# A change to a kernel

A Trainium2 kernel in Tile for eight cores. Each change is traced through the code before it is run; then its result is given, and at the end why.

## The inputs

From the reference program:

~~~python
D_MODEL = 2048
BATCH = 1
SEQ = 256
DEPTH = 2
CHUNK = 64
QBLOCK = 128
N_MIXERS = 2
N_SB_LAYERS = (DEPTH + 1) // 2
N_ML_LAYERS = DEPTH // 2
EPS = 1e-6
SB_HEADS = 16
SB_HEAD_DIM = D_MODEL // SB_HEADS
SB_WIDTH = SB_HEADS * SB_HEAD_DIM
ML_HEADS = 8
ML_QK_DIM = (D_MODEL // 2) // ML_HEADS
ML_V_DIM = D_MODEL // ML_HEADS
ML_QK_WIDTH = ML_HEADS * ML_QK_DIM
ML_V_WIDTH = ML_HEADS * ML_V_DIM
ML_IN_WIDTH = 2 * ML_QK_WIDTH + 2 * ML_V_WIDTH + 2 * ML_HEADS
N_GROUPS = 4
EXPERTS_PER_GROUP = 8
N_EXPERTS = N_GROUPS * EXPERTS_PER_GROUP
TOP_K = 2
EXPERT_FF = D_MODEL // 8
kernel_name = "hybrid_stickbreaking_mlstm_hmoe"
_drawn_inputs = setup_float32
def setup_float32(seed: int = 0) -> dict:
    key = jax.random.key(0)
    ks = jax.random.split(key, 20)
    f32 = jnp.float32
    nrm = lambda k, shape, scale: jax.random.normal(k, shape, f32) * scale
    x = nrm(ks[0], (BATCH, SEQ, D_MODEL), 1.0)
    norm_mix = 1.0 + nrm(ks[1], (DEPTH, D_MODEL), 0.01)
    norm_ffn = 1.0 + nrm(ks[2], (DEPTH, D_MODEL), 0.01)
    norm_final = 1.0 + nrm(ks[3], (D_MODEL,), 0.01)
    sb_w_in = nrm(ks[4], (N_SB_LAYERS, D_MODEL, 3 * SB_WIDTH), D_MODEL ** -0.5)
    sb_w_out = nrm(ks[5], (N_SB_LAYERS, SB_WIDTH, D_MODEL), SB_WIDTH ** -0.5)
    ml_w_in = nrm(ks[6], (N_ML_LAYERS, D_MODEL, ML_IN_WIDTH), D_MODEL ** -0.5)
    ml_b_i = nrm(ks[7], (N_ML_LAYERS, ML_HEADS), 0.1)
    ml_b_f = jnp.linspace(3.0, 6.0, ML_HEADS, dtype=f32)[None, :] + nrm(ks[8], (N_ML_LAYERS, ML_HEADS), 0.1)
    ml_g_head = 1.0 + nrm(ks[9], (N_ML_LAYERS, ML_V_WIDTH), 0.01)
    ml_w_out = nrm(ks[10], (N_ML_LAYERS, ML_V_WIDTH, D_MODEL), ML_V_WIDTH ** -0.5)
    moe_w_group = nrm(ks[11], (DEPTH, D_MODEL, N_GROUPS), D_MODEL ** -0.5)
    moe_b_group = nrm(ks[12], (DEPTH, N_GROUPS), 0.01)
    moe_w_expert = nrm(ks[13], (DEPTH, D_MODEL, N_EXPERTS), D_MODEL ** -0.5)
    moe_b_expert = nrm(ks[14], (DEPTH, N_EXPERTS), 0.01)
    moe_w1 = nrm(ks[15], (DEPTH, N_EXPERTS, D_MODEL, EXPERT_FF), D_MODEL ** -0.5)
    moe_w3 = nrm(ks[16], (DEPTH, N_EXPERTS, D_MODEL, EXPERT_FF), D_MODEL ** -0.5)
    moe_w2 = nrm(ks[17], (DEPTH, N_EXPERTS, EXPERT_FF, D_MODEL), EXPERT_FF ** -0.5)
    return {"x": x, "norm_mix": norm_mix, "norm_ffn": norm_ffn, "norm_final": norm_final,
            "sb_w_in": sb_w_in, "sb_w_out": sb_w_out,
            "ml_w_in": ml_w_in, "ml_b_i": ml_b_i, "ml_b_f": ml_b_f, "ml_g_head": ml_g_head,
            "ml_w_out": ml_w_out,
            "moe_w_group": moe_w_group, "moe_b_group": moe_b_group,
            "moe_w_expert": moe_w_expert, "moe_b_expert": moe_b_expert,
            "moe_w1": moe_w1, "moe_w3": moe_w3, "moe_w2": moe_w2}
def setup_float32(seed=0):
    import zlib
    import numpy as np
    out = dict(_drawn_inputs(seed))
    spreads = {}
    factors = {'norm_final': 34.599,
     'ml_b_i': 64.0,
     'ml_g_head': 13.208,
     'moe_b_group': 2.768,
     'moe_b_expert': 2.706}
    for name, (base, spread) in spreads.items():
        noise = np.random.default_rng([zlib.crc32(name.encode()), seed]).standard_normal(out[name].shape)
        drawn = base * np.exp(spread * noise) if base else spread * noise
        out[name] = __import__('jax').numpy.asarray(drawn.astype(out[name].dtype))
    for name, factor in factors.items():
        out[name] = (out[name] * factor).astype(out[name].dtype)
    return out
def setup_inputs():
    return {k: jnp.asarray(v).astype(jnp.bfloat16) for k, v in setup_float32(0).items()}
~~~

## The kernel

This version passes the check below. Parts that the changes do not touch are left out, as marked.

~~~python
from concourse import mybir
import concourse.bass as bass
from concourse.libnrt import PhysicalAddress, get_dma_mask_from_physical
BF = mybir.dt.bfloat16
F32 = mybir.dt.float32
I32 = mybir.dt.int32
AF = mybir.ActivationFunctionType
ALU = mybir.AluOpType
AX = mybir.AxisListType
GROUPS = [list(range(8))]
EPS = 1e-6
D = 2048
INFLIGHT = 0.875
CAP = 32
def input_shard_spec():
    c = ("core_a", "core_b", "hbm")
    return {
        "sb_w_out": (None, None, c),
        "ml_w_out": (None, None, c),
        "moe_w1": (None, c, None, None),
        "moe_w3": (None, c, None, None),
        "moe_w2": (None, c, None, None),
        "moe_w_group": (None, c, None),
        "moe_w_expert": (None, c, None),
    }
def kernel(tc, ins, outs):
    nc = tc.nc
    with ExitStack() as es:
        es.enter_context(nc.allow_low_precision(reason="bf16 operands"))
        _body(tc, nc, ins, outs, es)
from contextlib import ExitStack
def _body(tc, nc, ins, outs, es):
    consts = es.enter_context(tc.sbuf_pool(name="consts", bufs=1))
    wp = es.enter_context(tc.sbuf_pool(name="wp", bufs=1))
    act = es.enter_context(tc.sbuf_pool(name="act", bufs=1))
    tmp = es.enter_context(tc.sbuf_pool(name="tmp", bufs=1))
    pp = es.enter_context(tc.psum_pool(name="pp", bufs=5))
    ps = es.enter_context(tc.psum_pool(name="ps", bufs=3))
    spid = nc.sync.partition_id()
    vpid = nc.vector.partition_id()
    def big(dt=F32):
        return pp.tile([128, 512 if dt == F32 else 1024], dt, name="big", tag="big")
    def small(dt=F32):
        return ps.tile([128, 512 if dt == F32 else 1024], dt, name="small", tag="small")
    def exchange(*items):
        with tc.collective(replica_groups=GROUPS, shared_outs=[i[0] for i in items], sems=len(items)) as cc:
            ns = [cc.remote_dma_broadcast_einops(o, i, remote_sem=r, sizes={"p": 16} if "h" in pat else None, **{kind: pat}) for (o, i, kind, pat), r in zip(items, cc.sems)]
            for it, r, n in zip(items, cc.sems, ns):
                cc.wait_inc(r, n, acquire=[it[0]])
    NOSYNC = mybir.DependencyInfo(mybir.DependencyClass.NoSync, mybir.DependencyReason.SCHED_ONLY)
    SYNC = mybir.DependencyInfo(mybir.DependencyClass.Sync, mybir.DependencyReason.DATA)
    LNEXP = "natural_log_exp_and_others"
    def lnexp_after(prev):
        p = nc.scalar.preload_act_table_set(LNEXP)
        if prev is not None:
            tc.add_manual_dep(p.ins, prev.ins.name, NOSYNC, reason="table order")
    chain = []
    def wdma(out, in_, mb=0.25, free=False):
        halves = [(out, in_)]
        if not free:
            n = out.shape[1] // 2
            mb /= 2
            halves = [(out[:, :n], in_[:, :n]), (out[:, n:], in_[:, n:])]
        for o, i in halves:
            d = nc.sync.dma_start(out=o, in_=i)
            left = (INFLIGHT if sum(c[1] for c in chain) > 6 else 1.0) - mb
            if not free:
                for p, pmb in reversed(chain):
                    left -= pmb
                    if left < -0.01:
                        tc.add_manual_dep(d.ins, p.ins.name, SYNC, reason="dma pacing")
                        break
            chain.append((d, mb))
    vec0 = consts.tile([32, 128], BF, name="vec0")
    nc.scalar.dma_start(out=vec0[:], in_=ins["norm_mix"].rearrange("l (j p) -> (l j) p", p=128))
    x_in = ins["x"][0]
    xn = act.tile([128, 2, D], BF, name="xn", tag="xn")
    xv = x_in.rearrange("(a p) d -> p a d", p=128)
    for h in range(2):
        wdma(xn[:, :, 1024 * h : 1024 * h + 1024], xv[:, :, 1024 * h : 1024 * h + 1024], 0.5, True)
    vecs = consts.tile([64, 128], BF, name="vecs")
    nc.scalar.dma_start(out=vecs[0:32, :], in_=ins["norm_ffn"].rearrange("l (j p) -> (l j) p", p=128))
    nc.scalar.dma_start(out=vecs[32:48, :], in_=ins["norm_final"].rearrange("(j p) -> j p", p=128))
    nc.scalar.dma_start(out=vecs[48:64, :], in_=ins["ml_g_head"][0].rearrange("(j p) -> j p", p=128))
    xown = act.tile([128, 2, 256], BF, name="xown")
    wq = wp.tile([128, 16, 768], BF, name="wq", tag="wq")
    wqs = ins["sb_w_in"][0].rearrange("(j p) c -> p j c", p=128)
    for s in range(3):
        for h in range(2):
            wdma(wq[:, 8 * h : 8 * h + 8, 256 * s : 256 * s + 256], wqs[:, 8 * h : 8 * h + 8, bass.ds(spid * 256 + 2048 * s, 256)], 0.5, True)
    gfb = consts.tile([128, 256], BF, name="gfb")
    wo = []
    def load_wo(i):
        w = ins["sb_w_out" if i == 0 else "ml_w_out"][0].rearrange("(j p) c -> p j c", p=128)
        wo.append(wp.tile([128, 16, 256], BF, name=f"wo{i}", tag="wo"))
        for h in range(4):
            wdma(wo[i][:, 4 * h : 4 * h + 4, :], w[:, 4 * h : 4 * h + 4, :])
    def load_moe(l):
        w13 = [wp.tile([128, 4, 4, 512], BF, name=f"w13_{q}") for q in range(4)]
        w2 = [wp.tile([128, 8, 512], BF, name=f"w2_{q}") for q in range(4)]
        for q in range(4):
            for u, nm in enumerate(("moe_w1", "moe_w3")):
                for e in range(4):
                    wdma(
                        w13[q][:, e, :, 256 * u : 256 * u + 256],
                        ins[nm][l, e, 512 * q : 512 * q + 512, :].rearrange("(j p) f -> p j f", p=128),
                    )
        for e in range(4):
            for q in range(4):
                wdma(w2[q][:, 2 * e : 2 * e + 2, :], ins["moe_w2"][l, e, :, 512 * q : 512 * q + 512].rearrange("(a p) d -> p a d", p=128))
        return w13, w2
    wifb = consts.tile([128, 2, 16], BF, name="wifb")
    nc.sync.dma_start(out=wifb[:], in_=ins["ml_w_in"][0][bass.ds(spid * 256, 256), 6144:6160].rearrange("(a p) c -> p a c", p=128))
    row = consts.tile([1, 344], BF, name="row")
    nc.sync.dma_start(out=row[:, 88:344], in_=ins["norm_final"][bass.ds(spid * 256, 256)].rearrange("(o c) -> o c", o=1))
    load_wo(0)
    moe_w = load_moe(0)
    wm = wp.tile([128, 16, 768], BF, name="wm", tag="wq")
    wms = ins["ml_w_in"][0].rearrange("(j p) c -> p j c", p=128)
    for h in range(4):
        hs = slice(4 * h, 4 * h + 4)
        wdma(wm[:, hs, 0:256], wms[:, hs, bass.ds(spid * 128 + spid % 2 * 896, 256)])
    for u in range(2):
        for h in range(4):
            hs = slice(4 * h, 4 * h + 4)
            wdma(wm[:, hs, 256 + 256 * u : 512 + 256 * u], wms[:, hs, bass.ds(spid * 256 + 2048 + 2048 * u, 256)])
    lnexp_after(None)
    identf = consts.tile([128, 128], F32, name="identf")
    nc.gpsimd.memset(identf[:], 0.0)
    nc.gpsimd.affine_select(out=identf[:], in_=identf[:], pattern=[[-1, 128]], compare_op=ALU.not_equal, fill=1.0, base=0, channel_multiplier=1)
    ident = consts.tile([128, 128], BF, name="ident")
    nc.vector.tensor_copy(ident[:], identf[:])
    gT = consts.tile([128, 6, 16], F32, name="gT")
    onesb = consts.tile([128, 128], BF, name="onesb")
    nc.vector.memset(onesb[:], 1.0)
    mbias = consts.tile([128, 128], BF, name="mbias")
    nc.gpsimd.memset(mbias[:], 0.0)
    nc.gpsimd.affine_select(out=mbias[:], in_=mbias[:], pattern=[[1, 128]], compare_op=ALU.is_gt, fill=-1e30, base=0, channel_multiplier=-1)
    uincl = consts.tile([128, 128], F32, name="uincl")
    nc.gpsimd.memset(uincl[:], 1.0)
    nc.gpsimd.affine_select(out=uincl[:], in_=uincl[:], pattern=[[1, 128]], compare_op=ALU.is_ge, fill=0.0, base=0, channel_multiplier=-1)
    nrev = consts.tile([128, 128], F32, name="nrev")
    nc.gpsimd.memset(nrev[:], -1.0)
    nc.gpsimd.affine_select(out=nrev[:], in_=nrev[:], pattern=[[-1, 128]], compare_op=ALU.is_ge, fill=0.0, base=0, channel_multiplier=1)
    epsb = consts.tile([128, 1], F32, name="epsb")
    nc.vector.memset(epsb[:], EPS)
    onesf = consts.tile([128, 128], F32, name="onesf")
    nc.vector.memset(onesf[:], 1.0)
    nonesf = consts.tile([128, 128], F32, name="nonesf")
    nc.vector.memset(nonesf[:], -1.0)
    oneb = consts.tile([128, 1], BF, name="oneb")
    nc.vector.memset(oneb[:], 1.0)
    ustr = consts.tile([128, 128], BF, name="ustr")
    nc.gpsimd.memset(ustr[:], 1.0)
    nc.gpsimd.affine_select(out=ustr[:], in_=ustr[:], pattern=[[1, 128]], compare_op=ALU.is_gt, fill=0.0, base=0, channel_multiplier=-1)
    iota1 = consts.tile([128, 32], BF, name="iota1")
    nc.gpsimd.iota(iota1[:], pattern=[[1, 32]], base=1, channel_multiplier=0, allow_small_or_imprecise_dtypes=True)
    rep = consts.tile([32, 4, 8, 16], BF, name="rep")
    nc.gpsimd.memset(rep[:], 0.0)
    nc.gpsimd.affine_select(out=rep[:], in_=rep[:], pattern=[[-1, 4], [-4, 8], [0, 16]], compare_op=ALU.not_equal, fill=1.0, base=0, channel_multiplier=1)
    sl_i = consts.tile([128, 1], I32, name="sl_i")
    nc.gpsimd.iota(sl_i[:], pattern=[[0, 1]], base=0, channel_multiplier=1)
    nc.vector.tensor_single_scalar(sl_i[:], sl_i[:], 15, op=ALU.bitwise_and)
    sidl = consts.tile([128, 2], F32, name="sidl")
    for h in range(2):
        nc.vector.tensor_scalar(sidl[:, h : h + 1], sl_i[:], 1.0 + 16 * h, None, ALU.add)
    cbias = consts.tile([128, 128], BF, name="cbias")
    nc.gpsimd.memset(cbias[:], 0.0)
    nc.gpsimd.affine_select(out=cbias[:], in_=cbias[:], pattern=[[1, 128]], compare_op=ALU.is_ge, fill=1e30, base=0, channel_multiplier=-1)
    wrb = consts.tile([128, 2, 2, 36], BF, name="wrb")
# ... lines 171 to 178 left out
    rbb = consts.tile([128, 2, 36], BF, name="rbb")
    mlb = consts.tile([128, 2, 8], BF, name="mlb")
    def rstd_of(ssq, n, name):
        v = tmp.tile([128, 2], F32, name="rv")
        nc.scalar.activation(v[:], ssq, AF.Ln, scale=1.0 / n, bias=epsb[:])
        r = act.tile([128, 2], F32, name=name)
        nc.scalar.activation(r[:], v[:], AF.Exp, scale=-0.5)
        return r
    E = mybir.EngineType
    es.enter_context(tc.manual_schedule(engines={E.PE, E.DVE, E.Activation}))
    mm = lambda o, l, r, st=False: nc.tensor.matmul(o, lhsT=l, rhs=r, start=st, stop=True, skip_group_check=True)
    def warm(n, after=None):
        pt = small()
        for i in range(n):
            d = nc.tensor.matmul(pt[:].rearrange("p (a b) -> p a b", a=4), lhsT=ident[:], rhs=onesb[:].unsqueeze(1).to_broadcast([128, 4, 128]), start=True, stop=True)
            if after is not None and i == 0:
                tc.add_manual_dep(d.ins, after.ins.name, SYNC, reason="clock")
    def gains(dst, v, n):
        pt = small(BF)
        nc.tensor.transpose(pt[:, 0:n], v[:], ident[0:n, 0:n])
        nc.vector.tensor_copy(dst, pt[:, 0:n].rearrange("p (a b) -> p a b", b=16))
    warm(6)
    gains(gT[:, 0:2, :], vec0, 32)
    ssq0 = act.tile([128, 2, 2], F32, name="ssq0")
    junk = act.tile([128, 1024], BF, name="junk", tag="C")
    hT = act.tile([128, 16, 256], BF, name="hT")
    lo = act.tile([128, 16, 256], BF, name="lo", tag="lo")
    tps = []
    for q in range(4):
# ... lines 208 to 212 left out
        if q % 2 == 0:
            nc.vector.tensor_tensor(hT[:, 4 * q : 4 * q + 4, :], tp[:].rearrange("p (k t) -> p k t", k=4), gT[:, 0, 4 * q : 4 * q + 4].unsqueeze(2).to_broadcast([128, 4, 256]), ALU.mult)
        else:
            for k in range(4):
                nc.scalar.activation(hT[:, 4 * q + k, :], tp[:, 256 * k : 256 * k + 256], AF.Copy, scale=gT[:, 0, 4 * q + k : 4 * q + k + 1])
    for h in range(2):
        for a in range(2):
            nc.scalar.activation(junk[:], xn[:, a, 1024 * h : 1024 * h + 1024], AF.Square, accum_out=ssq0[:, a, h : h + 1])
    for j in range(16):
        nc.vector.scalar_tensor_tensor(lo[:, j, :], tps[j // 4][:, 256 * (j % 4) : 256 * (j % 4) + 256], gT[:, 0, j : j + 1], hT[:, j, :], ALU.mult, ALU.subtract)
    ss0 = act.tile([128, 2], F32, name="ss0")
    nc.vector.tensor_tensor(ss0[:], ssq0[:, :, 0], ssq0[:, :, 1], ALU.add)
    rs0 = rstd_of(ss0[:], D, "rs0")
    rB = act.tile([128, 1, 256], F32, name="rB", tag="pay")
    def proj_t(pt, s, half):
        for h in range(2):
            for j in range(8 * half, 8 * half + 8):
                nc.tensor.matmul(pt[:, 256 * h : 256 * h + 256], lhsT=wq[:, j, 256 * s + 128 * h : 256 * s + 128 * h + 128], rhs=hT[:, j, :], start=(j + h == 0), stop=(j == 15), skip_group_check=True)
    qT = act.tile([128, 2, 256], BF, name="qT")
    kT = act.tile([128, 2, 256], BF, name="kT")
# ... lines 233 to 245 left out
    vN = act.tile([128, 2, 256], F32, name="vN", tag="n2")
    pv0 = [big(), None]
    def proj_v0(a, u):
        for j in range(16):
            nc.tensor.matmul(pv0[a][:, 0:256], lhsT=(hT, lo)[u][:, j, 128 * a : 128 * a + 128], rhs=wq[:, j, 512:768], start=(u + j == 0), stop=(u + j == 16))
    proj_v0(0, 0)
    gains(gT[:, 2:6, :], vecs, 64)
# ... lines 253 to 262 left out
    for h in range(2):
        az = act.tile([128, 384], F32, name=f"az{h}", tag=("gB", "x2T")[h])
        nc.scalar.activation(az[:], zs[h][:, 0:384], AF.Abs)
        nc.scalar.activation(az[:], az[:], AF.Exp, scale=-1.0)
        nc.scalar.activation(az[:], az[:], AF.Ln, bias=1.0)
        sp = act.tile([128, 384], F32, name=f"sp{h}", tag=("xg", "r1")[h])
        nc.vector.scalar_tensor_tensor(sp[:], zs[h][:, 0:384], 0.0, az[:], ALU.max, ALU.add)
        sps.append(sp)
    nc.scalar.activation(vN[:, 0, :], pv0[0][:, 0:256], AF.Copy, scale=rs0[:, 0:1])
    gown = consts.tile([128, 6, 2], F32, name="gown")
    nc.vector.tensor_copy(gown[:], gT[:, :, bass.ds(vpid * 2, 2)])
    nc.vector.tensor_copy(xown[:], xn[:, :, bass.ds(vpid * 256, 256)])
    def suffix(h):
        z, sp = zs[h], sps[h]
        mm(z[:, 0:256], nrev[:], sp[:, 0:256])
        mm(z[:, 128:256], nonesf[:], sp[:, 256:384])
        mm(z[:, 256:384], nrev[:], sp[:, 256:384])
        A = act.tile([128, 384], F32, name=f"A{h}", tag=("gB", "x2T")[h])
        nc.scalar.activation(A[:], z[:, 0:384], AF.Exp)
        return A
    A = [suffix(0)]
# ... lines 284 to 288 left out
    proj_v0(1, 1)
    nc.scalar.activation(vN[:, 1, :], pv0[1][:, 0:256], AF.Copy, scale=rs0[:, 1:2])
    mm(po0[1][:, 0:256], vN[:, 0, 128:256], A[1][:, 0:256], True)
    oT = act.tile([128, 2, 256], BF, name="oT")
# ... lines 293 to 301 left out
    mlbo = consts.tile([128, 2, 1], F32, name="mlbo")
    nc.vector.tensor_copy(mlbo[:], mlb[:, :, bass.ds(vpid, 1)])
    wr = consts.tile([128, 2, 2, 36], F32, name="wr")
    wif = consts.tile([128, 2, 16], F32, name="wif")
    for dt in range(2):
        for l in range(2):
            nc.gpsimd.tensor_scalar(wr[:, l, dt, :], wrb[:, l, dt, :], gown[:, 2 + l, dt : dt + 1], None, ALU.mult)
        nc.gpsimd.tensor_scalar(wif[:, dt, :], wifb[:, dt, :], gown[:, 1, dt : dt + 1], None, ALU.mult)
    def out_proj(l, oT, px):
        gdiag = act.tile([128, 2, 128], F32, name="gdiag")
        for dt in range(2):
            nc.gpsimd.tensor_scalar(gdiag[:, dt, :], identf[:], gown[:, 2 + l, dt : dt + 1], None, ALU.mult)
        oall = act.tile([128, 2, 8, 256], BF, name="oall", tag="lo")
        exchange(*[(oall[:, h, :, 128 * a : 128 * a + 128], oT[:, h, 128 * a : 128 * a + 128], "repeat", "R p t -> S p R t") for h in range(2) for a in range(2)])
        warm(12)
        for h in range(2):
# ... lines 318 to 323 left out
    def gates_of(lg, gm, el, m8):
        gd = tmp.tile([128, 2, 4], F32, name="gd")
        nc.vector.tensor_tensor(gd[:], lg[:, :, 0:4], gm[:].to_broadcast([128, 2, 4]), ALU.subtract)
        ge = tmp.tile([128, 2, 4], F32, name="ge")
        nc.scalar.activation(ge[:], gd[:], AF.Exp)
        ed = tmp.tile([128, 2, 32], F32, name="ed")
        e2 = tmp.tile([128, 2, 1], F32, name="e2")
        gs = tmp.tile([128, 2, 1], F32, name="gs")
        nc.vector.tensor_tensor(ed[:], el[:], m8[:, :, 0:1].to_broadcast([128, 2, 32]), ALU.subtract)
        nc.vector.tensor_tensor(e2[:], m8[:, :, 1:2], m8[:, :, 0:1], ALU.subtract)
        nc.vector.tensor_reduce(gs[:], ge[:], AX.X, ALU.add)
        nc.scalar.activation(ed[:], ed[:], AF.Exp)
        nc.scalar.activation(e2[:], e2[:], AF.Exp)
        dn = tmp.tile([128, 2, 1], F32, name="dn")
        nc.vector.scalar_tensor_tensor(dn[:], e2[:], 1.0, gs[:], ALU.add, ALU.mult)
        nc.vector.reciprocal(dn[:], dn[:])
        gates = act.tile([128, 2, 32], F32, name="gates")
        nc.vector.tensor_tensor(gates[:], ed[:], dn[:].to_broadcast([128, 2, 32]), ALU.mult)
        return gates
    def router(l, px, gdiag, xT, w13, w2):
        sq = act.tile([128, 2, 256], BF, name="sq")
# ... lines 345 to 356 left out
        payL = act.tile([128, 74], F32, name="payL")
        nc.vector.tensor_copy(payL[:], pst[:, 0:74])
        recL = act.tile([128, 8, 74], F32, name="recL")
        exchange((recL[:], payL[:], "repeat", "R p f -> S p R f"))
        for a in range(2):
            for dt in range(2):
                mm(pn[a][:, 128 * dt : 128 * dt + 128], xT[:, dt, 128 * a : 128 * a + 128], gdiag[:, dt, :], dt == 0)
        warm(5)
        ssm = act.tile([128, 2], F32, name="ssm")
        nc.vector.tensor_reduce(ssm[:], recL[:].rearrange("p r (a c) -> p a c r", a=2)[:, :, 36, :], AX.X, ALU.add)
        st = act.tile([128, 2, 37], F32, name="st")
        got = nc.vector.tensor_reduce(st[:].rearrange("p a b -> p (a b)"), recL[:].rearrange("p r c -> p c r"), AX.X, ALU.add)
        warm(6, got)
        rs = rstd_of(ssm[:], D, "rs_moe")
        pay = act.tile([128, 2, 256], BF, name="pay", tag="pay")
        for a in range(2):
            nc.scalar.activation(pay[:, a, :], pn[a][:, 0:256], AF.Copy, scale=rs[:, a : a + 1])
        lg = act.tile([128, 2, 36], F32, name="lg")
        for a in range(2):
            nc.vector.scalar_tensor_tensor(lg[:, a, :], st[:, a, 0:36], rs[:, a : a + 1], rbb[:, l, :], ALU.mult, ALU.add)
        gm = tmp.tile([128, 2, 1], F32, name="gm")
        nc.vector.tensor_reduce(gm[:], lg[:, :, 0:4], AX.X, ALU.max)
        msk = tmp.tile([128, 2, 4], F32, name="msk")
        nc.vector.tensor_tensor(msk[:], lg[:, :, 0:4], gm[:].to_broadcast([128, 2, 4]), ALU.is_lt)
        el = act.tile([128, 2, 32], F32, name="el")
        for a in range(2):
            nc.vector.scalar_tensor_tensor(
                el[:, a, :].rearrange("p (g e) -> p g e", g=4), msk[:, a, :].unsqueeze(2).to_broadcast([128, 4, 8]), -1e30,
                lg[:, a, 4:36].rearrange("p (g e) -> p g e", g=4), ALU.mult, ALU.add)
        m8 = tmp.tile([128, 2, 8], F32, name="m8")
        for a in range(2):
            nc.vector.max(m8[:, a, :], el[:, a, :])
        sel = act.tile([128, 2, 32], BF, name="sel")
# ... lines 390 to 395 left out
        pm1 = act.tile([128, 2, 32], BF, name="pm1")
        nc.vector.scalar_tensor_tensor(pm1[:], ppos[:, 0:64].rearrange("p (a e) -> p a e", a=2), 1.0, sel[:], ALU.add, ALU.mult)
        ptp = small(BF)
        for a in range(2):
# ... lines 400 to 403 left out
        pmT = act.tile([32, 256], BF, name="pmT")
        nc.scalar.activation(pmT[:], ptp[0:32, 0:256], AF.Copy)
        S = act.tile([128, 2, 32, 32], BF, name="S", tag="hT")
        for c, a in ((1, 1), (0, 0), (0, 1), (1, 0)):
            eng, op = (nc.gpsimd, ALU.subtract) if c * a else (nc.vector, ALU.is_equal)
            eng.tensor_tensor(S[:, a, 16 * c : 16 * c + 16], iota1[:].unsqueeze(1).to_broadcast([128, 16, 32]), pm1[:, a, 16 * c : 16 * c + 16].unsqueeze(2).to_broadcast([128, 16, 32]), op)
        cnt = act.tile([1, 1], I32, name="cnt")
        nc.vector.tensor_reduce(cnt[:], pcnt[0:1, 0:32], AX.X, ALU.max)
        nc.vector.tensor_scalar(S[:, 1, 16:32], S[:, 1, 16:32], 0.0, None, ALU.is_equal)
        xd = act.tile([128, 2, 8, 128], BF, name="xd", tag="lo")
        xt = act.tile([128, 2, 8, 128], BF, name="xt", tag="xn")
        for c in range(2):
# ... lines 416 to 420 left out
            nc.vector.tensor_copy(xd[:, 1, 4 * c : 4 * c + 4].rearrange("p r s -> p (r s)"), pts[1][:])
        exchange(*[(xt[:, dt], xd[:, dt], "rearrange", "R p S c -> S p R c") for dt in range(2)])
        _, cv = nc.values_load_multi_w_load_instructions(cnt[:], min_val=0, max_val=256, skip_runtime_bounds_check_because="a count of 0/1 entries over 256 tokens")
        with tc.If(cv[0] > CAP):
            overflow(xT, pay, gates_of(lg, gm, el, m8), pm1, w13, w2)
        prep = []
        for e2 in range(2):
            pt = small() if e2 == 0 else big()
            for e in range(2):
                nc.tensor.matmul(pt[:, 256 * e : 256 * e + 256], lhsT=rep[:, 2 * e2 + e].rearrange("p r s -> p (r s)"), rhs=pmT[:], start=True, stop=True)
            prep.append(pt)
        warm(1)
        sc = act.tile([128, 2, 4, 256], BF, name="sc", tag="sc")
        for e2 in range(2):
            for h in range(2):
                nc.vector.tensor_scalar(sc[:, h, 2 * e2 : 2 * e2 + 2, :].rearrange("p a b -> p (a b)"), prep[e2][:], sidl[:, h : h + 1], None, ALU.is_equal)
        gates = gates_of(lg, gm, el, m8)
        nc.scalar.preload_act_table_set("silu_and_others")
        Sg = act.tile([128, 2, 4, 32], BF, name="Sg")
        for a in range(2):
            nc.vector.tensor_tensor(Sg[:, a], S[:, a, bass.ds(vpid * 4, 4)], gates[:, a, bass.ds(vpid * 4, 4)].unsqueeze(2).to_broadcast([128, 4, 32]), ALU.mult)
        return Sg, sc, xt
    def moe(l, px, gdiag, xT, w13, w2, while_waiting, while_sent):
# ... lines 444 to 449 left out
        si = tmp.tile([128, 256], F32, name="si")
        hid = act.tile([128, 256], BF, name="hid")
        hidT = act.tile([128, 2, 128], BF, name="hidT")
# ... lines 453 to 459 left out
        gsl = act.tile([128, 1], F32, name="gsl")
# ... lines 461 to 467 left out
        par = act.tile([128, 8, 256], BF, name="par", tag="C")
        parf = par[:].rearrange("p a b -> p (a b)")
        prec = act.tile([128, 6, 256], BF, name="prec")
        precl = act.tile([128, 2, 256], BF, name="precl", tag="xown")
        def evac(i, p, col, pt, w):
            if i % 2:
                nc.scalar.activation(parf[p, col : col + w], pt[p, 0:w], AF.Copy, scale=gsl[p, :])
            else:
                nc.vector.tensor_scalar(parf[p, col : col + w], pt[p, 0:w], gsl[p, :], None, ALU.mult)
        p3, p1 = slice(0, 96), slice(96, 128)
        for dc in range(4):
# ... lines 479 to 483 left out
        def last(pt, f, col, w):
            nc.tensor.matmul(pt[p1, 0:w], lhsT=hidT[:, f, 96:128], rhs=w2[col // 512][:, 6 + f, col % 512 : col % 512 + w], start=(f == 0), stop=(f == 1), tile_position=(0, 96))
# ... lines 486 to 496 left out
        pat = "R (h p) S c -> S (R p) h c"
        exchange((prec[:], par[p3], "rearrange", pat), (precl[:], par[p1], "rearrange", pat))
        slots = [prec[:, q] if q < 6 else precl[:, q - 6] for q in range(8)], [sc[:, q % 2, q // 2] for q in range(8)]
        while_sent(*slots)
        wake = tmp.tile([1, 1], F32, name="wake")
        lnexp_after(nc.scalar.activation(wake[:], xT[0:1, 0, 0:1], AF.Square))
        return slots
    def overflow(xT, pay, gates, pm1, w13, w2):
        gov = act.tile([128, 2, 4], F32, name="gov")
        nc.vector.tensor_scalar(gov[:], pm1[:, :, bass.ds(vpid * 4, 4)], CAP + 0.5, None, ALU.is_gt)
        nc.vector.tensor_tensor(gov[:], gov[:], gates[:, :, bass.ds(vpid * 4, 4)], ALU.mult)
        rec = wp.tile([128, 8, 512], BF, name="rec", tag="wo")
        exchange((rec[:], pay[:].rearrange("p a c -> p (a c)"), "repeat", "R p f -> S p R f"))
        xf = act.tile([128, 16, 256], BF, name="xf", tag="lo")
        with tc.For_i(0, 8, 1) as j2:
            pt = small()
            for k in range(2):
# ... lines 514 to 516 left out
        fpar = act.tile([128, 2, 8, 256], BF, name="fpar", tag="lo")
        fh = act.tile([128, 2, 4, 256], BF, name="fh", tag="C")
        with tc.For_i(0, 4, 1) as e:
            for a in range(2):
# ... lines 521 to 523 left out
                sf = tmp.tile([128, 256], F32, name="si")
                nc.scalar.activation(sf[:], pt[:, 0:256], AF.Silu)
                hf = tmp.tile([128, 256], F32, name="jn")
                nc.vector.tensor_tensor(hf[:], pt[:, 256:512], sf[:], ALU.mult)
                hb = tmp.tile([128, 256], BF, name="hb")
                nc.vector.tensor_scalar(hb[:], hf[:], gov[:, a, bass.ds(e, 1)], None, ALU.mult)
                pq = small(BF)
                for f in range(2):
                    nc.tensor.transpose(pq[:, 128 * f : 128 * f + 128], hb[:, 128 * f : 128 * f + 128], ident[:])
                nc.vector.tensor_copy(fh[:, a, bass.ds(e, 1), :].rearrange("p o c -> p (o c)"), pq[:, 0:256])
        with tc.For_i(0, 2, 1) as a:
            for dc in range(4):
                pt = small()
# ... lines 537 to 539 left out
        frec = wp.tile([128, 2, 8, 256], BF, name="frec", tag="wo")
        exchange(*[(frec[:, a], fpar[:, a], "rearrange", "R p S c -> S p R c") for a in range(2)])
        fs = act.tile([128, 512], F32, name="fs", tag="gB")
        for a in range(2):
            nc.vector.tensor_reduce(fs[:, 256 * a : 256 * a + 256], frec[:, a].rearrange("p r c -> p c r"), AX.X, ALU.add)
        for dt in range(2):
            pt = small()
            for a in range(2):
                nc.tensor.transpose(pt[:, 128 * a : 128 * a + 128], fs[:, 256 * a + 128 * dt : 256 * a + 128 * dt + 128], identf[:])
            nc.vector.tensor_tensor(xT[:, dt, :], xT[:, dt, :], pt[:, 0:256], ALU.add)
    px = [big(), big()]
    for dt in range(2):
# ... lines 552 to 554 left out
    x1T = act.tile([128, 2, 256], F32, name="x1T", tag="r1")
    pc = []
    def combine0(prec, sc, qs):
        for dt in range(2):
            for q in qs:
                mm(pc[dt][:, 0:256], prec[q][:, 128 * dt : 128 * dt + 128], sc[q], q == 0)
    def sent0(prec, sc):
        warm(4)
        pc.extend([big(), big()])
        combine0(prec, sc, range(6))
        warm(2)
    prec, sc = moe(0, px, gdiag, x1T, *moe_w, lambda: None, sent0)
    load_wo(1)
    moe_w = load_moe(1)
    x2T = act.tile([128, 2, 256], F32, name="x2T", tag="x2T")
    payA = act.tile([128, 256], BF, name="payA")
    payB = act.tile([128, 256], BF, name="payB")
    payG = act.tile([128, 8, 2, 3], F32, name="payG")
    pays = [payA[:], payB[:]]
    sq = act.tile([128, 2, 256], BF, name="sq")
    pts = []
    combine0(prec, sc, range(6, 8))
    for dt in range(2):
        pt = pc[dt]
        nc.vector.tensor_tensor(x2T[:, dt, :], x1T[:, dt, :], pt[:, 0:256], ALU.add)
        nc.scalar.activation(pays[dt], x2T[:, dt, :], AF.Copy, scale=gown[:, 1, dt : dt + 1])
        nc.vector.tensor_tensor(sq[:, dt, :], x2T[:, dt, :], x2T[:, dt, :], ALU.mult)
    pss = small()
# ... lines 583 to 588 left out
    for a in range(2):
        nc.vector.tensor_copy(payG[:, :, a, 0:2], pssv[:, a, 0:16].rearrange("p (g h) -> p h g", g=2))
    nc.vector.tensor_copy(payG[:, :, :, 2], pssv[:, :, 16].unsqueeze(1).to_broadcast([128, 8, 2]))
    recA = act.tile([128, 8, 256], BF, name="recA", tag="xn")
    recB = act.tile([128, 8, 256], BF, name="recB", tag="hT")
    recG = act.tile([128, 8, 6], F32, name="recG")
    pair = act.tile([128, 2, 256], BF, name="pair", tag="kT")
    snd, rq = pair[:, 0, :], pair[:, 1, :]
    block = ExitStack()
    cc = block.enter_context(tc.collective(replica_groups=GROUPS, shared_outs=[recA[:], recB[:], recG[:], rq], sems=4))
    cc.remote_dma_broadcast_einops(recA[:], payA[:], remote_sem=cc.sems[0], repeat="R p f -> S p R f")
    cc.remote_dma_broadcast_einops(recG[:], payG[:].rearrange("p h a c -> p h (a c)"), remote_sem=cc.sems[1], rearrange="R p S c -> S p R c")
    cc.remote_dma_broadcast_einops(recB[:], payB[:], remote_sem=cc.sems[2], repeat="R p f -> S p R f")
    for o, r in zip((recA, recG, recB), cc.sems):
        cc.wait_inc(r, 16, acquire=[o[:]])
    xg1 = lambda j: recA[:, j // 2, :] if j % 2 == 0 else recB[:, j // 2, :]
    pqk = big()
    pv = big()
    po = [big(), big()]
    mm1 = lambda o, l, r, j, first: nc.tensor.matmul(o, lhsT=l, rhs=r, start=first, stop=(j == 15), skip_group_check=True)
    def proj_qk(u, js):
        for j in js:
            mm1(pqk[:, 256 * u : 256 * u + 256], wm[:, j, 128 * u : 128 * u + 128], xg1(j), j, j + u == 0)
    def proj_v(a, js):
        for j in js:
            mm1(pv[:, 256 * a : 256 * a + 256], xg1(j)[:, 128 * a : 128 * a + 128], wm[:, j, 256:512], j, j + a == 0)
    def proj_o(a, js):
        for j in js:
            mm1(po[a][:, 0:256], xg1(j)[:, 128 * a : 128 * a + 128], wm[:, j, 512:768], j, j == 0)
# ... lines 618 to 624 left out
    st1 = act.tile([128, 2, 3], F32, name="st1")
    nc.vector.tensor_reduce(st1[:].rearrange("p a c -> p (a c)"), recG[:].rearrange("p r c -> p c r"), AX.X, ALU.add)
    rs1 = rstd_of(st1[:, :, 2], D, "rs1")
    ifv = act.tile([128, 2, 2], F32, name="ifv")
    for a in range(2):
        nc.vector.scalar_tensor_tensor(ifv[:, a, :], st1[:, a, 0:2], rs1[:, a : a + 1], mlbo[:].rearrange("p g o -> p (g o)"), ALU.mult, ALU.add)
    lf = act.tile([128, 2], F32, name="lf")
    af = tmp.tile([128, 2], F32, name="af")
    nc.scalar.activation(af[:], ifv[:, :, 1], AF.Abs)
    nc.scalar.activation(af[:], af[:], AF.Exp, scale=-1.0)
    nc.scalar.activation(af[:], af[:], AF.Ln, bias=1.0)
    rsk = act.tile([128, 2], F32, name="rsk")
    nc.vector.tensor_scalar(rsk[:], rs1[:], 128.0**-0.5, None, ALU.mult)
    ir1 = act.tile([128, 2], F32, name="ir1")
    nc.vector.reciprocal(ir1[:], rs1[:])
    nc.vector.scalar_tensor_tensor(lf[:], ifv[:, :, 1], 0.0, af[:], ALU.min, ALU.subtract)
    qk = act.tile([128, 2, 256], BF, name="qk", tag="qT")
    mine, other = vpid % 2, (vpid + 1) % 2
    nc.vector.tensor_copy(snd, pqk[:, bass.ds(other * 256, 256)])
    nc.vector.tensor_copy(qk[:, bass.ds(mine, 1), :].rearrange("p o t -> p (o t)"), pqk[:, bass.ds(mine * 256, 256)])
    for arm in tc.SwitchCoreId([E.Pool], n=128):
        peer = PhysicalAddress.from_phys(arm.pa.phys ^ 1)
        cc.remote_dma(rq, snd, remote_sem=cc.sems[3], pid=peer.pnc, routing_id=peer.rid, dma_engine_mask=get_dma_mask_from_physical(arm.pa.phys, peer.phys))
    cc.wait_inc(cc.sems[3], 16, acquire=[rq])
    block.close()
    pb = small()
    nc.tensor.matmul(pb[:, 0:1], lhsT=uincl[:], rhs=lf[:, 0:1], start=True, stop=True)
    nc.tensor.matmul(pb[:, 1:2], lhsT=uincl[:], rhs=lf[:, 1:2], start=True, stop=False)
    nc.tensor.matmul(pb[:, 1:2], lhsT=onesf[:], rhs=lf[:, 0:1], start=False, stop=True)
    proj_v(1, ev[:4])
    proj_v(0, od[:4])
    bc = act.tile([128, 2], F32, name="bc")
    nc.vector.tensor_copy(bc[:], pb[:, 0:2])
    ac = act.tile([128, 2], F32, name="ac")
    nc.vector.tensor_tensor(ac[:], ifv[:, :, 0], bc[:], ALU.subtract)
    par_ = small()
    for a in range(2):
        nc.tensor.matmul(par_[0:1, 128 * a : 128 * a + 128], lhsT=ac[:, a : a + 1], rhs=identf[:], start=True, stop=True)
    arow = act.tile([1, 256], F32, name="arow")
    nc.vector.tensor_copy(arow[:], par_[0:1, 0:256])
    mrow = act.tile([1, 256], F32, name="mrow")
    nc.vector.tensor_tensor_scan(mrow[:], arow[:], arow[:], 0.0, ALU.max, ALU.max)
    proj_v(1, od[:4])
    proj_v(0, ev[4:])
    proj_v(0, od[4:])
    nc.vector.tensor_copy(qk[:, bass.ds(other, 1), :].rearrange("p o t -> p (o t)"), rq)
    pkq = big()
    mm(pkq[:, 0:256], qk[:, 1, 0:128], qk[:, 0, :], True)
    mm(pkq[:, 256:384], qk[:, 1, 128:256], qk[:, 0, 128:256])
    pm = small()
    mm(pm[:, 0:256], onesf[0:1, :], mrow[:], True)
    mm(pm[:, 256:384], onesf[0:1, :], mrow[:, 128:256])
    mm(pm[:, 0:128], ident[:], cbias[:])
    mm(pm[:, 256:384], ident[:], cbias[:])
    for a in range(2):
        mm(pm[:, 384 + a : 385 + a], mrow[:, 128 * a : 128 * a + 128], onesf[0:1, 0:1])
    proj_v(1, ev[4:])
    proj_v(1, od[4:])
    ex = act.tile([128, 384], F32, name="ex", tag="hid")
    nc.scalar.activation(ex[:, 0:256], pm[:, 0:256], AF.Exp, scale=-1.0, bias=ac[:, 0:1])
    nc.scalar.activation(ex[:, 256:384], pm[:, 256:384], AF.Exp, scale=-1.0, bias=ac[:, 1:2])
    emm = act.tile([128, 2], F32, name="emm")
    nc.vector.tensor_tensor(emm[:], bc[:], pm[:, 384:386], ALU.add)
    nc.scalar.activation(emm[:], emm[:], AF.Exp, scale=-1.0)
    WT = act.tile([128, 384], BF, name="WT")
    nc.vector.scalar_tensor_tensor(WT[:, 0:256], pkq[:, 0:256], rsk[:, 0:1], ex[:, 0:256], ALU.mult, ALU.mult)
    nc.vector.scalar_tensor_tensor(WT[:, 256:384], pkq[:, 256:384], rsk[:, 1:2], ex[:, 256:384], ALU.mult, ALU.mult)
    vx = act.tile([128, 2, 256], BF, name="vx")
    for a in range(2):
        nc.scalar.activation(vx[:, a, :], pv[:, 256 * a : 256 * a + 256], AF.Copy, scale=rs1[:, a : a + 1])
    proj_o(0, ev)
    proj_o(0, od)
    so = act.tile([128, 2, 256], F32, name="so", tag="gB")
    def clamp(a):
        nc.vector.tensor_scalar(so[:, a, :], po[a][:, 0:256], rs1[:, a : a + 1], -80.0, ALU.mult, ALU.max)
    def soexp(a):
        nc.scalar.activation(so[:, a, :], so[:, a, :], AF.Exp, scale=-1.0)
    def soln(a):
        nc.scalar.activation(so[:, a, :], so[:, a, :], AF.Ln, bias=1.0)
    pden = small()
    mm(pden[:, 0:1], WT[:, 0:128], oneb[:], True)
    mm(pden[:, 1:2], WT[:, 128:256], oneb[:])
    mm(pden[:, 1:2], WT[:, 256:384], oneb[:])
    pn = [small(), small()]
    mm(pn[0][:, 0:256], WT[:, 0:128], vx[:, 0, :], True)
    mm(pn[1][:, 0:256], WT[:, 128:256], vx[:, 0, :], True)
    mm(pn[1][:, 0:256], WT[:, 256:384], vx[:, 1, :])
    proj_o(1, ev)
    proj_o(1, od)
    clamp(0)
    nc.vector.tensor_tensor(emm[:], emm[:], ir1[:], ALU.mult)
    soexp(0)
    cd = act.tile([128, 2], F32, name="cd")
    nc.scalar.activation(cd[:], pden[:, 0:2], AF.Abs)
    nc.vector.tensor_tensor(cd[:], cd[:], emm[:], ALU.max)
    nc.vector.reciprocal(cd[:], cd[:])
    cd2 = act.tile([128, 2], F32, name="cd2")
    nc.vector.scalar_tensor_tensor(cd2[:], cd[:], 1.0 / 256, cd[:], ALU.mult, ALU.mult)
    soln(0)
    ssn = tmp.tile([128, 2], F32, name="ssn")
    jn = tmp.tile([128, 256], F32, name="jn")
    nc.scalar.activation(jn[:], pn[0][:, 0:256], AF.Square, accum_out=ssn[:, 0:1])
    soexp(0)
    nc.scalar.activation(jn[:], pn[1][:, 0:256], AF.Square, accum_out=ssn[:, 1:2])
    lcd = act.tile([128, 2], F32, name="lcd")
    nc.scalar.activation(lcd[:], cd[:], AF.Ln)
    nc.vector.tensor_tensor(ssn[:], ssn[:], cd2[:], ALU.mult)
    nc.scalar.activation(ssn[:], ssn[:], AF.Ln, bias=epsb[:])
    for a in range(2):
        nc.scalar.activation(ssn[:, a : a + 1], ssn[:, a : a + 1], AF.Exp, scale=-0.5, bias=lcd[:, a : a + 1])
    clamp(1)
    soexp(1)
    soln(1)
    soexp(1)
    og = act.tile([128, 2, 256], BF, name="og", tag="kT")
    for a in range(2):
        nc.vector.scalar_tensor_tensor(og[:, a, :], pn[a][:, 0:256], ssn[:, a : a + 1], so[:, a, :], ALU.mult, ALU.mult)
    px = [big(), big()]
    for dt in range(2):
        mm(px[dt][:, 0:256], identf[:], x2T[:, dt, :], True)
    tp = [small(BF), small(BF)]
    oT1 = act.tile([128, 2, 256], BF, name="oT")
    for a in range(2):
        for et in range(2):
            nc.tensor.transpose(tp[et][:, 128 * a : 128 * a + 128], og[:, a, 128 * et : 128 * et + 128], ident[:])
    nc.vector.tensor_scalar(oT1[:, 0, :], tp[0][:, 0:256], gown[:, 5, 0:1], None, ALU.mult)
    nc.scalar.activation(oT1[:, 1, :], tp[1][:, 0:256], AF.Copy, scale=gown[:, 5, 1:2])
    gdiag = out_proj(1, oT1, px)
    x3T = act.tile([128, 2, 256], F32, name="x3T", tag="r1")
    p4 = []
    def combine1(prec, sc, qs):
        for a in range(2):
            for q in qs:
                mm(p4[a][:, 0:256], sc[q][:, 128 * a : 128 * a + 128], prec[q])
    def residual():
        p4.extend([big() for a in range(2)])
        for a in range(2):
            for dt in range(2):
                mm(p4[a][:, 128 * dt : 128 * dt + 128], x3T[:, dt, 128 * a : 128 * a + 128], identf[:], dt == 0)
    def sent1(prec, sc):
        combine1(prec, sc, range(6))
    prec, sc = moe(1, px, gdiag, x3T, *moe_w, residual, sent1)
    payf = [act.tile([128, 256], BF, name=f"payf{a}") for a in range(2)]
    recf = act.tile([128, 2, 8, 256], BF, name="recf", tag="hT")
    ssf = act.tile([128, 2, 1], F32, name="ssf")
    rsf = act.tile([128, 2, 8, 1], F32, name="rsf")
    jf = [act.tile([128, 256], BF, name=f"jf{a}", tag=("hid", "kT")[a]) for a in range(2)]
    combine1(prec, sc, range(6, 8))
    square = lambda a: nc.scalar.activation(jf[a][:], p4[a][:, 0:256], AF.Square, accum_out=ssf[:, a, :])
    weigh = lambda a: nc.vector.tensor_tensor(payf[a][:], p4[a][:, 0:256], gfb[:], ALU.mult)
    for a in range(2):
        square(a)
        weigh(1 - a)
    ag = "R p f -> S p R f"
    exchange(*[i for a in range(2) for i in ((rsf[:, a], ssf[:, a], "repeat", ag), (recf[:, 1 - a], payf[1 - a][:], "repeat", ag))])
    ov = outs[0][0].rearrange("(a p) d -> p a d", p=128)
    ob = act.tile([128, 2, 8, 256], BF, name="ob", tag="xn")
    v = [tmp.tile([128, 1], F32, name=f"vf{a}") for a in range(2)]
    for a in range(2):
        nc.vector.tensor_reduce(v[a][:], rsf[:, a], AX.XY, ALU.add)
        nc.scalar.activation(v[a][:], v[a][:], AF.Ln, scale=1.0 / D, bias=epsb[:])
        nc.scalar.activation(v[a][:], v[a][:], AF.Exp, scale=-0.5)
    for a in (1, 0):
        for lo_, n in ((0, 2), (2, 2), (4, 4)) if a == 1 else ((0, 4), (4, 4)):
            nc.vector.tensor_scalar(ob[:, a, lo_ : lo_ + n], recf[:, a, lo_ : lo_ + n], v[a][:], None, ALU.mult)
            nc.sync.dma_start(out=ov[:, a, 256 * lo_ : 256 * (lo_ + n)], in_=ob[:, a, lo_ : lo_ + n].rearrange("p r c -> p (r c)"))
~~~

## The check

Each version is built for the chip and then run in the instruction-level simulator with its race detector on. The run must end, and the outputs must be finite and agree with the reference within bounds. A version can fail by a data race, a semaphore race, a deadlock, NaN or inf, wrong values, a read of memory that it has not written, or a refusal by the build. The simulator fills memory that was never written with NaN and refuses most reads of bytes that still belong to an earlier tile. Tile gives a tile its slot at its first write; tiles of one tag take their slots in the order in which the code first writes them, while other ready work may be reordered; a deadlock over slots is found when the kernel is built.

## Change 1, to the kernel above

~~~diff
--- before.py
+++ after.py
@@ -1,6 +1,6 @@
 from concourse import mybir
 import concourse.bass as bass
-from concourse.libnrt import PhysicalAddress, get_dma_mask_from_physical
+from concourse.libnrt import PhysicalAddress, get_dma_mask_from_physical, logical_to_physical_core_id
 BF = mybir.dt.bfloat16
 F32 = mybir.dt.float32
 I32 = mybir.dt.int32
@@ -36,6 +36,7 @@
     tmp = es.enter_context(tc.sbuf_pool(name="tmp", bufs=1))
     pp = es.enter_context(tc.psum_pool(name="pp", bufs=5))
     ps = es.enter_context(tc.psum_pool(name="ps", bufs=3))
+    pid = nc.partition_id()
     spid = nc.sync.partition_id()
     vpid = nc.vector.partition_id()
     def big(dt=F32):
@@ -765,7 +766,7 @@
         combine1(prec, sc, range(6))
     prec, sc = moe(1, px, gdiag, x3T, *moe_w, residual, sent1)
     payf = [act.tile([128, 256], BF, name=f"payf{a}") for a in range(2)]
-    recf = act.tile([128, 2, 8, 256], BF, name="recf", tag="hT")
+    recf = [act.tile([128, 7, 256], BF, name=f"recf{a}", tag=("hT", "lo")[a]) for a in range(2)]
     ssf = act.tile([128, 2, 1], F32, name="ssf")
     rsf = act.tile([128, 2, 8, 1], F32, name="rsf")
     jf = [act.tile([128, 256], BF, name=f"jf{a}", tag=("hid", "kT")[a]) for a in range(2)]
@@ -774,17 +775,32 @@
     weigh = lambda a: nc.vector.tensor_tensor(payf[a][:], p4[a][:, 0:256], gfb[:], ALU.mult)
     for a in range(2):
         square(a)
-        weigh(1 - a)
-    ag = "R p f -> S p R f"
-    exchange(*[i for a in range(2) for i in ((rsf[:, a], ssf[:, a], "repeat", ag), (recf[:, 1 - a], payf[1 - a][:], "repeat", ag))])
+        weigh(a)
+    with tc.collective(replica_groups=GROUPS, shared_outs=[rsf[:], recf[0][:], recf[1][:]], sems=4) as cc:
+        for a in range(2):
+            n = cc.remote_dma_broadcast_einops(rsf[:, a], ssf[:, a], remote_sem=cc.sems[a], repeat="R p f -> S p R f")
+        for a in range(2):
+            cc.wait_inc(cc.sems[a], n, acquire=[rsf[:, a]])
+        for arm in tc.SwitchCoreId([E.Pool], n=256):
+            me, node = arm.logical % 8, arm.node_id_4
+            phys = [logical_to_physical_core_id(arm.logical - me + r, node) for r in range(8)]
+            masks = [get_dma_mask_from_physical(p, phys[0]) for p in phys]
+            root = PhysicalAddress.from_phys(phys[0], node_id=node)
+            for a in range(2):
+                if me:
+                    cc.remote_dma(recf[a][:, me - 1], payf[a][:], remote_sem=cc.sems[2 + a], pid=root.pnc, routing_id=root.rid, dma_engine_mask=masks[me])
+                else:
+                    cc.wait_inc(cc.sems[2 + a], sum(m.bit_count() for m in masks[1:]), acquire=[recf[a][:]])
     ov = outs[0][0].rearrange("(a p) d -> p a d", p=128)
     ob = act.tile([128, 2, 8, 256], BF, name="ob", tag="xn")
     v = [tmp.tile([128, 1], F32, name=f"vf{a}") for a in range(2)]
-    for a in range(2):
-        nc.vector.tensor_reduce(v[a][:], rsf[:, a], AX.XY, ALU.add)
-        nc.scalar.activation(v[a][:], v[a][:], AF.Ln, scale=1.0 / D, bias=epsb[:])
-        nc.scalar.activation(v[a][:], v[a][:], AF.Exp, scale=-0.5)
-    for a in (1, 0):
-        for lo_, n in ((0, 2), (2, 2), (4, 4)) if a == 1 else ((0, 4), (4, 4)):
-            nc.vector.tensor_scalar(ob[:, a, lo_ : lo_ + n], recf[:, a, lo_ : lo_ + n], v[a][:], None, ALU.mult)
-            nc.sync.dma_start(out=ov[:, a, 256 * lo_ : 256 * (lo_ + n)], in_=ob[:, a, lo_ : lo_ + n].rearrange("p r c -> p (r c)"))
+    with tc.If(pid == 0):
+        for a in range(2):
+            nc.vector.tensor_reduce(v[a][:], rsf[:, a], AX.XY, ALU.add)
+            nc.scalar.activation(v[a][:], v[a][:], AF.Ln, scale=1.0 / D, bias=epsb[:])
+            nc.scalar.activation(v[a][:], v[a][:], AF.Exp, scale=-0.5)
+        for a in range(2):
+            for lo_, n in (0, 1), (1, 3), (4, 4):
+                got = recf[a][:, lo_ - 1 : lo_ - 1 + n] if lo_ else payf[a][:].unsqueeze(1)
+                nc.vector.tensor_scalar(ob[:, a, lo_ : lo_ + n], got, v[a][:], None, ALU.mult)
+                nc.sync.dma_start(out=ov[:, a, 256 * lo_ : 256 * (lo_ + n)], in_=ob[:, a, lo_ : lo_ + n].rearrange("p r c -> p (r c)"))
~~~

### Trace

1. The hunks in order:
   - Import: adds `logical_to_physical_core_id`.
   - Top of `_body`: adds `pid = nc.partition_id()` beside `spid` and `vpid`.
   - `recf`: one `[128, 2, 8, 256]` tile with tag "hT" becomes two `[128, 7, 256]` tiles with tags "hT" and "lo".
   - `weigh(1 - a)` becomes `weigh(a)`, touching the two PSUM banks of `p4`.
   - The final `exchange` becomes an explicit collective with four semaphores. `rsf` is still broadcast, while `payf` goes only to core 0 from arms of `tc.SwitchCoreId([E.Pool], n=256)`.
   - The tail, with its reductions, Ln and Exp, scaling and output DMAs, moves under `tc.If(pid == 0)`. Slot 0 of each row now comes from `payf`.

2. Slots. `recf[0]` and `recf[1]` each take 7 * 256 * 2 = 3584 bytes per partition. Tag "hT" holds `hT` at 16 * 256 * 2 = 8192 bytes, and tag "lo" holds `lo` and `oall` at 8192 bytes. Each tag takes its maximum, so neither slot grows. Space is unaffected.

3. Is a former "lo" tenant still live? The printed order for layer 1 is `oall` in `out_proj(1, ...)`, then `xd` in `router`, then `xf` and `fpar` in `overflow`, then `recf[1]`. `xd` is last read as the source of the exchange that fills `xt`, and `overflow` is called after that exchange in the text. No printed line after `moe(1, ...)` reads any of them. For "hT", `recB` precedes `S` of the second router. `S` is last read by the printed `Sg` product, before `moe` returns. Both new tiles therefore wait only on earlier tenants that finish without them, and no slot cycle appears.

4. `square(0)`, `weigh(0)`, `square(1)`, `weigh(1)`. ScalarE reads `p4[0]` while VectorE may want the same bank. The Trainium skill's PSUM page says that even two reads by different engines on one bank and quadrant collide. Does anything order them? Both go through tile accesses in the same PSUM tile, and Tile serializes same-bank pairs of two engines within a tensor. The old order avoided the stall; the new one pays it, without a collision. Outputs `jf[a]`, `ssf[:, a, :]` and `payf[a]` are disjoint.

5. `rsf` path. Trip a=0 broadcasts `ssf[:, 0]` on `cc.sems[0]`, and trip a=1 broadcasts `ssf[:, 1]` on `cc.sems[1]`. The saved `n` is the second return value. Both transfers have identical shape, dtype and pattern, so that value fits the first as well. Each semaphore has one wait for the full count, and `rsf[:, a]` is acquired after it.

6. Destination indices at core 0. Core me=1 writes `recf[a][:, 0]`, me=4 writes `recf[a][:, 3]`, and me=7 writes `recf[a][:, 6]`. All seven slots are written once each. The readers: `(0, 1)` takes `payf[a][:].unsqueeze(1)` of shape [128, 1, 256]. `(1, 3)` takes `recf[a][:, 0:3]`, cores 1 to 3, and `(4, 4)` takes `recf[a][:, 3:7]`, cores 4 to 7. Output columns start at 0, 256 and 1024, with widths 256, 768 and 1024, covering 2048. Core 0 owns columns 0 to 255, so its `payf` is the right slot 0. No unwritten slot is read and no index leaves its tile.

7. Semaphore counts. A sender passes `masks[me]`, computed from `(phys[me], phys[0])`, the same source-destination order as the pair transfer `(arm.pa.phys, peer.phys)`. The root waits for `sum(m.bit_count() for m in masks[1:])`.
   The passing pair transfer waits for 16 on one `remote_dma`. Does a bit count fit? That constant fits a 16-engine mask with one increment per engine. The DMA page says a semaphore counts participating engines, each posting +1 after its data, but for local HWDGE the issuer fills up to 16. For the remote call with a narrower mask, the Trainium skill does not say. If all masks have 16 bits, both readings give 7 * 16 = 112. If some are narrower, the explicit sum follows the per-engine reading.

8. Seven senders share one semaphore per a. That page warns that intermediate counts identify no particular DMA. Here the only wait is for the sum over all seven, so no subset can meet it. The a=0 and a=1 streams use `sems[2]` and `sems[3]` separately. An early pass could not arise unless the total were short.

9. Is the wait on the right core only? `me = arm.logical % 8` picks the root arm at me=0, and `logical - me + r` rebuilds the group of eight. For core 0, `phys[0]` is its own core. For core 5, `5 - 5 + 0 = 0` gives the same root. Non-root arms send twice without waiting; the root waits on `sems[2]`, then `sems[3]`. Those increments depend only on the senders reaching their arms. Senders reach them after the `rsf` waits, which every core has already supplied by sending first. No cycle follows.

10. Could a remote write land before the root's slot is free? Both `recf` tiles are named in `shared_outs`, as `rq` is in the passing collective, which likewise sends by `remote_dma` inside a Pool switch after broadcasts. The root acquires `recf[a]` in its arm, and the VectorE reads come later in a Tile block on the same tile. Tile generates the edge from the Pool access to the VectorE access. `payf` is written by VectorE before the sends and is never rewritten.

11. The `If`. `pid` is taken on all engines, and the body uses VectorE, ScalarE and SP. `pid == 0` is a runtime comparison of the same kind as `cv[0] > CAP`. Inside, `v[a]` is reduced from `rsf` before Ln and Exp, which use the `natural_log_exp` set preloaded by `lnexp_after` in `moe`. `ob` takes tag "xn", 8192 bytes, as before; its previous tenant `xt` belongs to `moe`. `scalar1=v[a]` is a [128, 1] operand in SBUF. The operands are legal.

12. Arithmetic. The row is `p4 * gfb` rounded to bf16, times the reciprocal root of the mean square. Since `rsf[:, a]` holds eight partial sums, the XY reduction gives the full sum. Values on core 0 match the previous version.

13. Cores 1 to 7 no longer write `outs[0]`. Is that an unwritten output? Previously every core wrote all 2048 columns with identical data, so the result was replicated. No printed line says whose copy is compared. If all copies were, seven would hold NaN. The explicit group root and the `If` suit a result taken from core 0, but that remains the main exposure.

14. Weighing. No printed line produces a race, a short wait or a wrong index. The riskiest new access is the VectorE read of `recf[a][:, lo_ - 1 : ...]`, closed by `cc.wait_inc(cc.sems[2 + a], sum(m.bit_count() ...), acquire=[recf[a][:]])`. Residual risks are the comparison of other cores' outputs, which would show as NaN, and the builder's handling of a wait inside one arm. The forecast is a pass with moderate confidence.

Verdict before the run: it passes the check (chance of passing: 66 in 100).

### Result

The version passed the check.

## Why change 1 passed

A near version read memory that it had not written, or went out of bounds:

~~~text
concourse.bass_interp.WorkerFailure: Worker process crashed during simulation: 2 (exit code 1), 3 (exit code 1), 4 (exit code 1), 5 (exit code 1), 7 (exit code 1), 8 (exit code 1)
Worker 2 raised RuntimeError: Attempt to read data for sbuf tensor recf0_2333 (id: 231) accessed memory that's potentially conflicting with
- S_1910 (line 406, id: 188)
(The other workers' errors are in this exception's `raised`, and on stderr.)
~~~

From that version to this one:

~~~diff
--- before.py
+++ after.py
@@ -37,4 +37,5 @@
     pp = es.enter_context(tc.psum_pool(name="pp", bufs=5))
     ps = es.enter_context(tc.psum_pool(name="ps", bufs=3))
+    pid = nc.partition_id()
     spid = nc.sync.partition_id()
     vpid = nc.vector.partition_id()
@@ -794,11 +795,12 @@
     ob = act.tile([128, 2, 8, 256], BF, name="ob", tag="xn")
     v = [tmp.tile([128, 1], F32, name=f"vf{a}") for a in range(2)]
-    for a in range(2):
-        nc.vector.tensor_reduce(v[a][:], rsf[:, a], AX.XY, ALU.add)
-        nc.scalar.activation(v[a][:], v[a][:], AF.Ln, scale=1.0 / D, bias=epsb[:])
-        nc.scalar.activation(v[a][:], v[a][:], AF.Exp, scale=-0.5)
-    for a in range(2):
-        for lo_, n in (0, 1), (1, 3), (4, 4):
-            got = recf[a][:, lo_ - 1 : lo_ - 1 + n] if lo_ else payf[a][:].unsqueeze(1)
-            nc.vector.tensor_scalar(ob[:, a, lo_ : lo_ + n], got, v[a][:], None, ALU.mult)
-            nc.sync.dma_start(out=ov[:, a, 256 * lo_ : 256 * (lo_ + n)], in_=ob[:, a, lo_ : lo_ + n].rearrange("p r c -> p (r c)"))
+    with tc.If(pid == 0):
+        for a in range(2):
+            nc.vector.tensor_reduce(v[a][:], rsf[:, a], AX.XY, ALU.add)
+            nc.scalar.activation(v[a][:], v[a][:], AF.Ln, scale=1.0 / D, bias=epsb[:])
+            nc.scalar.activation(v[a][:], v[a][:], AF.Exp, scale=-0.5)
+        for a in range(2):
+            for lo_, n in (0, 1), (1, 3), (4, 4):
+                got = recf[a][:, lo_ - 1 : lo_ - 1 + n] if lo_ else payf[a][:].unsqueeze(1)
+                nc.vector.tensor_scalar(ob[:, a, lo_ : lo_ + n], got, v[a][:], None, ALU.mult)
+                nc.sync.dma_start(out=ov[:, a, 256 * lo_ : 256 * (lo_ + n)], in_=ob[:, a, lo_ : lo_ + n].rearrange("p r c -> p (r c)"))
~~~

The easiest break is the read of `recf[a]` on the seven cores that receive nothing. Every sender's `cc.remote_dma(recf[a][:, me - 1], ..., pid=root.pnc, routing_id=root.rid, ...)` targets the root. Elsewhere, `recf[0]` has a name and the "hT" slot, but nothing writes its bytes. That slot's previous tenant is `S` (tag "hT").

The near version ran the scaling loop on every core. Its message says that a read of `recf0_2333` met bytes conflicting with `S_1910`, which fits exactly. The rule comes from the check: most reads of bytes that still belong to an earlier tile are refused.

`with tc.If(pid == 0):`, with `pid = nc.partition_id()`, confines the whole tail to the core that receives. There, seven senders fill slots 0 to 6 and the `(0, 1)` piece comes from the core's own `payf[a]`. The count announced in the root's arm, `sum(m.bit_count() for m in masks[1:])`, holds the later reads: `wait_inc` executes nothing, and a dependent after the join waits for the largest total over the arms.

The same block also stops the other cores from writing `outs[0]`; the run passed with those writes gone. The message names `S` and `recf0` only; a refusal for `recf1` is not shown.

On a chip. No chip run of this version is shown, and a pass in the simulator leaves that open.

The trace in hindsight. The forecast was right, but the trace never named the seven non-root cores' read of `recf` as the danger, so its reasons only partly cover it. Step 6 decided core 0's indices correctly. Step 9 is false: "the root waits on `sems[2]`, then `sems[3]`" and "Senders reach them after the `rsf` waits"; here `wait_inc` runs nothing and holds later accesses to the acquired buffers, not these sends. Step 10's "from the Pool access to the VectorE access" is false: the acquired count holds the read. Step 14 credits the wait with closing the `recf` read; on non-root cores no `recf` wait is declared in their arm, and `tc.If(pid == 0)` closes it. Step 7's mask count rested on a guess, and step 13's doubt is settled by the pass: missing writes on cores 1 to 7 did not fail the check.

To carry over. When a broadcast to all cores becomes a send to one root, check on each other core who writes the receive tile before any remaining read of it, and whether those reads are confined to the root.
